# A change to a kernel

A Trainium2 kernel in Tile for eight cores. Each change is traced through the code before it is run; then its result is given, and at the end why.

## The inputs

From the reference program:

~~~python
D_MODEL = 1024
BATCH = 1
SEQ = 512
DEPTH = 2
N_MIXERS = 2
FOURIER_GROUPS = 4
FOURIER_GROUP_DIM = D_MODEL // FOURIER_GROUPS
RET_HEADS = 4
RET_QK_DIM = D_MODEL // RET_HEADS
RET_V_DIM = 2 * RET_QK_DIM
RET_CHUNK = 128
ROPE_BASE = 10000.0
D_FF = -(-8 * D_MODEL // (3 * 256)) * 256
EPS = 1e-6
kernel_name = "hybrid_fourier_retention_adaln_encoder"
_drawn_inputs = setup_float32
def setup_float32(seed: int = 0) -> dict:
    key = jax.random.key(0)
    ks = jax.random.split(key, 14)
    D, F = D_MODEL, D_FF
    n_four = len(range(0, DEPTH, N_MIXERS))
    n_ret = len(range(1, DEPTH, N_MIXERS))
    ret_in_w = 2 * RET_HEADS * RET_QK_DIM + 2 * RET_HEADS * RET_V_DIM
    ret_v_w = RET_HEADS * RET_V_DIM
    nrm = lambda k, shape, s: jax.random.normal(k, shape, jnp.float32) * s
    return {
        "x": nrm(ks[0], (BATCH, SEQ, D), 1.0),
        "c": nrm(ks[1], (BATCH, D), 1.0),
        "w_ada": nrm(ks[2], (DEPTH, D, 6 * D), 0.5 * D ** -0.5),
        "b_ada": nrm(ks[3], (DEPTH, 6 * D), 0.01),
        "norm_mix_g": 1.0 + nrm(ks[4], (DEPTH, D), 0.02),
        "norm_ffn_g": 1.0 + nrm(ks[5], (DEPTH, D), 0.02),
        "w_fourier_out": nrm(ks[6], (n_four, D, D), D ** -0.5),
        "w_ret_in": nrm(ks[7], (n_ret, D, ret_in_w), D ** -0.5),
        "w_ret_out": nrm(ks[8], (n_ret, ret_v_w, D), ret_v_w ** -0.5),
        "w_ffn_in": nrm(ks[9], (DEPTH, D, 2 * F), D ** -0.5),
        "w_ffn_out": nrm(ks[10], (DEPTH, F, D), F ** -0.5),
        "final_norm_g": 1.0 + nrm(ks[11], (D,), 0.02),
        "w_ada_final": nrm(ks[12], (D, 2 * D), 0.5 * D ** -0.5),
        "b_ada_final": nrm(ks[13], (2 * D,), 0.01),
    }
def setup_float32(seed=0):
    import zlib
    import numpy as np
    out = dict(_drawn_inputs(seed))
    spreads = {}
    factors = {'b_ada': 3.445,
     'norm_mix_g': 6.683,
     'norm_ffn_g': 6.915,
     'final_norm_g': 2.977,
     'b_ada_final': 4.284}
    for name, (base, spread) in spreads.items():
        noise = np.random.default_rng([zlib.crc32(name.encode()), seed]).standard_normal(out[name].shape)
        drawn = base * np.exp(spread * noise) if base else spread * noise
        out[name] = __import__('jax').numpy.asarray(drawn.astype(out[name].dtype))
    for name, factor in factors.items():
        out[name] = (out[name] * factor).astype(out[name].dtype)
    return out
def setup_inputs():
    return {k: jnp.asarray(v).astype(jnp.bfloat16) for k, v in setup_float32(0).items()}
~~~

## The kernel

This version passes the check below.

~~~python
from contextlib import ExitStack
import numpy as np
import ml_dtypes
import concourse.bass as bass
from concourse import mybir
from concourse.replica_groups import get_cc_xor_peer_info
BF = mybir.dt.bfloat16
F32 = mybir.dt.float32
I32 = mybir.dt.int32
ACT = mybir.ActivationFunctionType
ALU = mybir.AluOpType
GROUPS = [list(range(8))]
EPS = 1e-6
FT = [(0, 128), (128, 128), (256, 96)]
def input_shard_spec():
    all3 = ("core_a", "core_b", "hbm")
    return {
        "c": (None, all3),
        "x": (None, None, all3),
        "w_fourier_out": (None, ("core_a", "core_b"), None),
        "w_ada": (None, all3, None),
        "w_ada_final": (all3, None),
        "w_ffn_out": (None, all3, None),
        "w_ret_out": (None, ("core_a", "core_b"), None),
    }
def _tables():
    bf = ml_dtypes.bfloat16
    common = np.zeros((128, 128 + 2 * 514))
    common[:, 0:128] = np.eye(128)
    freq = np.concatenate([np.arange(0, 257, 2), np.arange(1, 256, 2)])
    th = 2 * np.pi * ((np.arange(256)[:, None] * freq[None, :]) % 512) / 512
    st = np.concatenate([np.cos(th), np.sin(th)], 1) / np.sqrt(512.0)
    common[:, 128:] = st.reshape(2, 128, 514).transpose(1, 0, 2).reshape(128, 1028)
    common = common.astype(bf)
    n = np.arange(256)
    ang = 2 * np.pi * ((n[:, None] * n[None, :]) % 256) / 256
    dft = np.stack([np.cos(ang), -np.sin(ang)], 0) / 16.0
    dft = dft.reshape(2, 2, 128, 2, 128).transpose(3, 2, 1, 0, 4).reshape(2, 128, 512).astype(bf)
    inv = 10000.0 ** (-np.arange(128) / 128.0)
    lgf = np.log1p(-np.exp2(-5.0 - np.arange(4)))
    lgb = lgf[::-1]
    mask = np.zeros((8, 128, 2, 4, 128))
    rope = np.zeros((8, 128, 2, 2, 128))
    j = np.arange(128)
    toks = lambda e, a: 64 * (j // 16) + 32 * a + 16 * e + j % 16
    for c in range(8):
        h, e = c // 2, c % 2
        for a in range(2):
            q = toks(e, a)
            for st, (sa, se) in enumerate([(0, e), (0, 1 - e), (1, e), (1, 1 - e)]):
                d = q[None, :] - toks(se, sa)[:, None]
                mask[c, :, a, st] = np.exp(np.abs(d) * np.where(d >= 0, lgf[h], lgb[h])) / 16.0
            rope[c, :, a, 0] = np.cos(q[None] * inv[:, None])
            rope[c, :, a, 1] = np.sin(q[None] * inv[:, None])
    rett = np.concatenate([mask.reshape(8, 128, 1024), rope.reshape(8, 128, 512)], 2).astype(bf)
    return common, dft, rett
def kernel(tc, ins, outs):
    nc = tc.nc
    out = outs[0]
    common_np, dft_np, ret_np = _tables()
    common_d = nc.inline_tensor(common_np, name="tab_common")
    dft_d = nc.inline_tensor(dft_np, name="tab_dft")
    ret_d = nc.inline_tensor(ret_np, name="tab_ret")
    with tc.sbuf_pool(name="sb", bufs=1) as sb, tc.sbuf_pool(name="xp", bufs=1) as xp, tc.sbuf_pool(
        name="wk", bufs=2
    ) as wk, tc.psum_pool(name="pm", bufs=5) as pmain, tc.psum_pool(name="pq", bufs=3) as psmall, ExitStack() as stack:
        T = lambda name, shape, dt=BF, tag=None: sb.tile(shape, dt, name=name, tag=tag or name)
        W = lambda name, shape, dt=BF, tag=None: wk.tile(shape, dt, name=name, tag=tag or name)
        PM = lambda shape, dt=F32: pmain.tile(shape, dt, name="psm", tag="m")
        PQ = lambda shape, dt=F32: psmall.tile(shape, dt, name="psq", tag="s")
        mm = nc.tensor.matmul
        V, A = nc.vector, nc.scalar
        def load(dst, src, on=None, eng=None):
            d = (eng or nc.sync).dma_start(out=dst, in_=src)
            if on is not None:
                after(d, on)
            return d
        def after(d, on):
            tc.add_manual_dep(
                d.ins, on.ins.name, mybir.DependencyInfo(mybir.DependencyClass.Sync, mybir.DependencyReason.DATA), reason="load order"
            )
        inflight = []
        def paced(dst, src, on):
            d = load(dst, src, on)
            if len(inflight) >= 3:
                after(d, inflight[-3])
            inflight.append(d)
        ada = [T(f"ada{l}", [128, 6144]) for l in range(2)]
        ccol = T("ccol", [128, 1])
        A.preload_act_table_set("silu_and_others")
        xg = T("xg", [128, 4, 128])
        load(xg[:], ins["x"][0].rearrange("(a p) d -> p a d", p=128))
        load(ccol[:], ins["c"][0].rearrange("(p o) -> p o", o=1), eng=nc.scalar)
        for o in (0, 1024):
            load(ada[0][:, o : o + 1024], ins["w_ada"][0, :, o : o + 1024])
        vec1 = T("vec1", [64, 128])
        vec2 = T("vec2", [88, 128])
        ident_t = T("ident_t", [128, 128])
        ident = ident_t[:]
        load(vec1[0:48, :], ins["b_ada"][0].rearrange("(a p) -> a p", p=128), eng=nc.scalar)
        load(ident_t[:], common_d[:, 0:128], eng=nc.scalar)
        load(vec1[48:64, :], ins["norm_mix_g"].rearrange("l (a p) -> (l a) p", p=128), eng=nc.gpsimd)
        load(vec2[0:48, :], ins["b_ada"][1].rearrange("(a p) -> a p", p=128), eng=nc.gpsimd)
        load(vec2[48:64, :], ins["norm_ffn_g"].rearrange("l (a p) -> (l a) p", p=128), eng=nc.gpsimd)
        load(vec2[64:80, :], ins["b_ada_final"].rearrange("(a p) -> a p", p=128), eng=nc.gpsimd)
        load(vec2[80:88, :], ins["final_norm_g"].rearrange("(a p) -> a p", p=128), eng=nc.gpsimd)
        wfo = T("wfo", [128, 2, 1024])
        wfo_src = ins["w_fourier_out"][0].rearrange("(a p) d -> p a d", p=128)
        load(wfo[:, :, 0:512], wfo_src[:, :, 0:512])
        pid = nc.sync.partition_id()
        hd = pid // 2
        dft_t = T("dft_t", [128, 2, 2, 128])
        seqt = T("seqt", [128, 2, 514])
        wfi, wfx = [], []
        for l in range(2):
            wfi.append(T(f"wfi{l}", [128, 2, 8, 352], tag=("wfi0", "ada0")[l]))
            wfx.append(T(f"wfx{l}", [128, 3, 1024], tag=f"wfx{l}"))
        wadaf = T("wadaf", [128, 2048], tag="wfx0")
        wq = T("wq", [128, 8, 256])
        wkk = T("wkk", [128, 8, 256])
        wv = T("wv", [128, 8, 512])
        wg = T("wg", [128, 8, 512])
        wro = T("wro", [128, 4, 1024], tag="wfi0")
        rett = T("rett", [128, 1536])
        rett_src = ret_d[bass.ds(pid, 1)].rearrange("o p f -> (o p) f")
        rsrc = ins["w_ret_in"][0].rearrange("(a p) f -> p a f", p=128)
        wsrc = ins["w_ret_out"][0].rearrange("(a p) d -> p a d", p=128)
        def load_ffn_in(l, t, on=None, k0=0, k1=8, load=load):
            src = ins["w_ffn_in"][l].rearrange("(a p) f -> p a f", p=128)
            load(wfi[l][:, t, k0:k1], src[:, k0:k1, bass.ds(pid * 352 + 2816 * t, 352)], on)
        def load_ffn_out(l, on=None, load=load):
            for m in range(2):
                load(wfx[l][:, m, :], ins["w_ffn_out"][l, 128 * m : 128 * m + 128, :], on)
            load(wfx[l][0:96, 2, :], ins["w_ffn_out"][l, 256:352, :], on)
        def load_wg(k, on):
            load(wg[:, k : k + 2], rsrc[:, k : k + 2, bass.ds(hd * 512 + 4096, 512)], on)
        def loads_after(stage, on):
            if stage == "ss":
                load(dft_t[:].rearrange("p k s i -> p (k s i)"), dft_d[bass.ds(pid % 2, 1)].rearrange("o p f -> (o p) f"), on)
                load(seqt[:], common_d[:, 128:1156].rearrange("p (k f) -> p k f", k=2))
                load(wfo[:, :, 512:1024], wfo_src[:, :, 512:1024])
            elif stage == "vec":
                load(ada[0][:, 2048:3072], ins["w_ada"][0, :, 2048:3072], on)
            elif stage == "msa":
                load(ada[0][:, 3072:4096], ins["w_ada"][0, :, 3072:4096], on)
            elif stage == "msb":
                load(ada[0][:, 4096:5120], ins["w_ada"][0, :, 4096:5120], on)
                load_ffn_in(0, 0, on, 0, 4)
            elif stage == "oa":
                load(ada[0][:, 5120:6144], ins["w_ada"][0, :, 5120:6144], on)
            elif stage == "oa2":
                load_ffn_in(0, 0, on, 4, 8)
                load_ffn_in(0, 1, on, 0, 2)
            elif stage == "ob":
                for k0, k1 in ((2, 5), (5, 8)):
                    load_ffn_in(0, 1, on, k0, k1)
            elif stage == "h0b":
                load_ffn_out(0, on)
                load(ada[1][:, 0:2048], ins["w_ada"][1, :, 0:2048], on)
            elif stage == "h0":
                load(wkk[:], rsrc[:, :, bass.ds(hd * 256 + 1024, 256)], on)
            elif stage == "y0a":
                load(wq[:], rsrc[:, :, bass.ds(hd * 256, 256)], on)
                for k in (0, 4):
                    load(wv[:, k : k + 4], rsrc[:, k : k + 4, bass.ds(hd * 512 + 2048, 512)], on)
                load_wg(0, on)
            elif stage == "hra":
                load(rett[:, 1024:1536], rett_src[:, 1024:1536], on)
            elif stage == "y0b":
                for k in (2, 4, 6):
                    load_wg(k, on)
            elif stage == "hr":
                for o in range(2048, 5120, 1024):
                    paced(ada[1][:, o : o + 1024], ins["w_ada"][1, :, o : o + 1024], on)
                paced(rett[:, 0:1024], rett_src[:, 0:1024], on)
                for k in range(4):
                    paced(wro[:, k], wsrc[:, k], on)
            elif stage == "kv":
                paced(ada[1][:, 5120:6144], ins["w_ada"][1, :, 5120:6144], on)
                for o in (0, 1024):
                    paced(wadaf[:, o : o + 1024], ins["w_ada_final"][:, o : o + 1024], on)
                for k in (0, 4):
                    load_ffn_in(1, 0, on, k, k + 4, paced)
            elif stage == "hf":
                for k in (0, 4):
                    load_ffn_in(1, 1, on, k, k + 4)
            elif stage == "rrb":
                load_ffn_out(1, on)
        warm_t = T("warm_t", [128, 512])
        V.memset(warm_t[:], 0.0)
        ones = T("ones", [128, 128])
        V.memset(ones[:], 1.0 / 1024.0)
        ones2 = T("ones2", [128, 128])
        V.memset(ones2[:], 1.0 / 512.0)
        epsc = T("epsc", [128, 1], F32)
        V.memset(epsc[:], EPS)
        X = lambda name, shape, dt=BF: xp.tile(shape, dt, name=name)
        ssx = X("ssx", [128, 8, 4], F32)
        xx = X("xx", [128, 8, 64])
        mra = [X("mra0", [128, 8, 2], F32), X("mra1", [128, 8, 16], F32)]
        mrg = [X(f"mrg{i}", [128, 8, 8], F32) for i in range(2)]
        mrs = X("mrs", [128, 8, 16], F32)
        mrb1 = X("mrb1", [128, 8, 24], F32)
        mrc1 = X("mrc1", [128, 8, 24], F32)
        hx = {n: [[X(f"{n}{a}{h}", [128, 8, 4, 32]) for h in range(2)] for a in range(2)] for n in ("h0_", "hr_", "hf_")}
        yx = {n: [[X(f"{n}{a}{h}", [128, 8, 128]) for h in range(2)] for a in range(2)] for n in ("ym_", "y0_", "y1_")}
        for n, a in (("ym_", 0), ("y1_", 1)):
            yx[n][a][1:] = [X(f"{n}{a}{h}", [128, 8, 64]) for h in (1, 2)]
        rr = [[X(f"rr{a}{h}", [128, 8, 64]) for h in range(2)] for a in range(2)]
        kp = [X(f"kp{a}", [128, 256]) for a in range(2)]
        vp = [X(f"vp{a}", [128, 512]) for a in range(2)]
        fx = [X(f"fin{a}", [128, 8, 256]) for a in range(2)]
        pairs = sum(hx.values(), []) + sum(yx.values(), []) + rr
        dsts = [ssx, xx] + mra + mrg + [mrs, mrb1, mrc1] + sum(pairs, []) + kp + vp + fx
        shared = [["h0_10", "h0_11"], ["hf_10", "hf_11"], ["fin0", "fin0b"], ["kp0", "vp0", "vp1", "kp1"]]
        names = [d.name for d in dsts] + [f.name + "b" for f in fx]
        group_of = {n: g for g in shared for n in g}
        first_of = {n: group_of[n][0] if n in group_of else n for n in names}
        firsts = sorted(set(first_of.values()), key=names.index)
        cc = stack.enter_context(tc.collective(replica_groups=GROUPS, shared_outs=[d[:] for d in dsts], sems=len(firsts)))
        sem_of = {n: cc.sems[firsts.index(first_of[n])] for n in names}
        sent = {}
        def arrives(key, inc, view):
            g = group_of.get(key, [key])
            sent[key] = (inc, view)
            if key == g[-1]:
                cc.wait_inc(sem_of[key], sum(sent[n][0] for n in g), acquire=[sent[n][1] for n in g])
        def exchange(dst, src, **pat):
            view, key = dst if isinstance(dst, tuple) else (dst[:], dst.name)
            arrives(key, cc.remote_dma_broadcast_einops(view, src[:], remote_sem=sem_of[key], **pat), view)
        def gather(dst, src):
            exchange(dst, src, repeat="R p f -> S p R f")
        def alltoall(dst, src):
            exchange(dst, src, rearrange="R P S F -> S P R F")
        def to_peer(dst, src):
            sem = sem_of[dst.name]
            for arm in tc.SwitchCoreId([mybir.EngineType.Pool], n=512):
                p = get_cc_xor_peer_info(arm.logical, 1, node_id_4=arm.node_id_4)
                cc.remote_dma(
                    dst[:], src[:], remote_sem=sem, pid=p.peer_pid, routing_id=p.peer_routing_id, dma_engine_mask=p.peer_dma_mask
                )
            arrives(dst.name, 16, dst[:])
        stack.enter_context(
            tc.manual_schedule(engines={mybir.EngineType.PE, mybir.EngineType.Activation, mybir.EngineType.DVE})
        )
        voff = (nc.vector.partition_id() % 2) * 16
        def warm(n):
            p = PM([128, 256])
            for _ in range(n):
                mm(p[:], lhsT=warm_t[:, 0:128], rhs=warm_t[:, 0:256], start=True, stop=True)
        def table_log():
            A.preload_act_table_set("natural_log_exp_and_others")
        def table_silu():
            A.preload_act_table_set("silu_and_others")
        def rsqrt(x, v, scale=1.0):
            A.activation(out=x[:], in_=v[:], func=ACT.Ln, scale=scale, bias=epsc[:, 0:1])
            A.activation(out=x[:], in_=x[:], func=ACT.Exp, scale=-0.5)
        warm(18)
        csil = T("csil", [128, 1])
        def partial_mods(n, parts):
            pr = PQ([128, n])
            cols = [w[:, o : o + 128] for w in parts for o in range(0, w.shape[1], 128)]
            for m, w in enumerate(cols):
                mm(pr[:, m : m + 1], lhsT=w, rhs=csil[:], start=True, stop=True)
            return pr
        def mods(recv, parts, bias):
            n = recv.shape[2]
            s = T("s_" + recv.name, [128, n], F32)
            i = V.tensor_add(out=s[:], in0=partial_mods(n, parts)[:], in1=bias)
            gather(recv, s)
            return i
        def mod_sum(dst, recv):
            return V.tensor_reduce(out=dst, in_=recv.rearrange("p r m -> p m r"), axis=mybir.AxisListType.X, op=ALU.add)
        ss = T("ss", [128, 4], F32)
        for t in range(4):
            if t < 2:
                junk = W("junk", [128, 128], tag="t1")
                A.activation(out=junk[:], in_=xg[:, t, :], func=ACT.Square, accum_out=ss[:, t : t + 1])
            else:
                junk = W("junkv", [128, 128], tag="sq")
                last = V.scalar_tensor_tensor(
                    out=junk[:], in0=xg[:, t, :], scalar=1.0, in1=xg[:, t, :], op0=ALU.mult, op1=ALU.mult, accum_out=ss[:, t : t + 1]
                )
        gather(ssx, ss)
        loads_after("ss", last)
        A.activation(out=csil[:], in_=ccol[:], func=ACT.Silu)
        table_log()
        pvec = PM([128, 64], BF)
        nc.tensor.transpose(pvec[:], vec1[:], ident[0:64, 0:64])
        pm0 = partial_mods(16, [ada[0][:, 0:2048]])
        px = PM([128, 512], BF)
        for t in range(4):
            nc.tensor.transpose(px[:, 128 * t : 128 * t + 128], xg[:, t, :], ident)
        xsend = T("xsend", [128, 8, 64])
        r = T("r", [128, 4], F32)
        mod_sum(r[:], ssx[:])
        negr = T("negr", [128, 4], F32)
        rsqrt(r, r, 1.0 / 1024.0)
        vt = T("vt", [128, 152], F32)
        vb = T("vb", [128, 152], F32)
        vt1, vt2 = vt[:, 0:128], vt[:, 128:152]
        def vectors(o, p):
            cols = slice(o, o + p.shape[1])
            V.tensor_copy(out=vt[:, cols], in_=p[:])
            V.tensor_scalar(out=vb[:, cols], in0=vt[:, cols], scalar1=0.125, scalar2=None, op0=ALU.mult)
        vectors(0, pvec)
        vbg = T("vbg", [128, 8], F32)
        loads_after("vec", V.scalar_tensor_tensor(out=vbg[:], in0=vb[:, 8:16], scalar=0.125, in1=vt1[:, 48:56], op0=ALU.add, op1=ALU.mult))
        s0 = T("s0", [128, 8, 2], F32)
        t0 = T("t0", [128, 8], F32)
        V.tensor_tensor(out=t0[:], in0=pm0[:, 8:16], in1=vt1[:, 48:56], op=ALU.mult)
        V.tensor_add(out=s0[:, :, 0], in0=pm0[:, 0:8], in1=vb[:, 0:8])
        last = V.tensor_add(out=s0[:, :, 1], in0=t0[:], in1=vbg[:])
        alltoall(mra[0], s0)
        loads_after("msa", last)
        V.tensor_scalar(out=negr[:], in0=r[:], scalar1=-1.0, scalar2=None, op0=ALU.mult)
        xs = T("xs", [128, 6, 128])
        for i, k in enumerate([0, 1, 2, 3, 2, 3]):
            f = (r if i < 4 else negr)[:, k : k + 1]
            if i in (0, 1, 2):
                A.activation(out=xs[:, i, :], in_=xg[:, k, :], func=ACT.Copy, scale=f)
            else:
                V.tensor_scalar(out=xs[:, i, :], in0=xg[:, k, :], scalar1=f, scalar2=None, op0=ALU.mult)
        fold = T("fold", [128, 2, 1024])
        def fold_mm(s, o):
            p = PM([128, 512])
            for k in range(2):
                mm(p[:], lhsT=dft_t[:, k, s, :], rhs=wfo[:, k, 512 * o : 512 * o + 512], start=(k == 0), stop=(k == 1))
            return fold[:, s, 512 * o : 512 * o + 512], p[:]
        for s in range(2):
            dst, src = fold_mm(s, 0)
            A.copy(out=dst, in_=src)
        A.copy(out=xsend[:].rearrange("p s t -> p (s t)"), in_=px[:])
        alltoall(xx, xsend)
        mod0 = T("mod0", [128, 48], F32)
        mod1 = T("mod1", [128, 48], F32)
        modf = T("modf", [128, 16], F32)
        def gs_of(name, sc, ng):
            g = T(name, [128, 8], F32)
            V.scalar_tensor_tensor(out=g[:], in0=sc, scalar=1.0, in1=ng, op0=ALU.add, op1=ALU.mult)
            return g
        ps = []
        for s in range(2):
            p = PM([128, 258])
            for par, (o, n) in enumerate([(0, 129), (129, 128)]):
                for k in range(4):
                    mm(
                        p[:, o : o + n], lhsT=xs[:, k + 2 * par * (k // 2), :], rhs=seqt[:, k % 2, 257 * s + o : 257 * s + o + n],
                        start=(k == 0), stop=(k == 3),
                    )
            ps.append(p)
        shg = T("shg", [128, 4], F32)
        mod_sum(shg[:, 0:2], mra[0][:])
        V.tensor_scalar(out=shg[:, 2:3], in0=shg[:, 1:2], scalar1=-1.0, scalar2=None, op0=ALU.mult)
        folds = [fold_mm(0, 1)]
        pm0 = partial_mods(8, [ada[0][:, 2048:3072]])
        folds.append(fold_mm(1, 1))
        sg0 = T("s_mrg0", [128, 8], F32)
        pvec = PQ([128, 88], BF)
        nc.tensor.transpose(pvec[:], vec2[:], ident[0:88, 0:88])
        gm = T("gm", [128, 2, 512])
        part = lambda v, a: v.rearrange("p b (r a i) -> p b r a i", r=4, a=2)[:, :, :, a, :]
        direct = lambda s, a: part(ps[s][:, 0:258].rearrange("p (b i) -> p b i", b=2)[:, :, 0:128], a)
        mirror = lambda s, a: part(ps[s][:, 1:257].rearrange("p (b i) -> p b i", b=2)[:, :, ::-1], a)
        lower = lambda s, a: part(gm[:, s, 0:256].rearrange("p (i b) -> p b i", b=2), a)
        upper = lambda s, a: part(gm[:, s, 256:512].rearrange("p (i b) -> p b i", b=2), a)
        for a in range(2):
            V.tensor_scalar(out=lower(0, a), in0=direct(0, a), scalar1=shg[:, 1:2], scalar2=None, op0=ALU.mult)
            if a == 0:
                A.activation(out=lower(1, a), in_=direct(1, a), func=ACT.Copy, scale=shg[:, 1:2])
                V.scalar_tensor_tensor(
                    out=gm[:, 0, 0:1], in0=shg[:, 0:1], scalar=512.0**0.5, in1=gm[:, 0, 0:1], op0=ALU.mult, op1=ALU.add
                )
            V.tensor_scalar(out=upper(0, a), in0=mirror(0, a), scalar1=shg[:, 1:2], scalar2=None, op0=ALU.mult)
            if a == 0:
                loads_after("msb", V.tensor_add(out=sg0[:], in0=pm0[:], in1=vb[:, 16:24]))
                gather(mrg[0], sg0)
            if a == 0:
                A.activation(out=upper(1, a), in_=mirror(1, a), func=ACT.Copy, scale=shg[:, 2:3])
                for dst, src in folds:
                    A.copy(out=dst, in_=src)
            else:
                V.tensor_scalar(out=lower(1, a), in0=direct(1, a), scalar1=shg[:, 1:2], scalar2=None, op0=ALU.mult)
                V.tensor_scalar(out=upper(1, a), in0=mirror(1, a), scalar1=shg[:, 2:3], scalar2=None, op0=ALU.mult)
        mod_sum(mod0[:, 16:24], mrg[0][:])
        vectors(64, pvec)
        vbb = T("vbb", [128, 48], F32)
        identf = T("identf", [128, 128], F32)
        gmt = gm[:].rearrange("p s (r a t) -> p s r a t", r=8, a=2)
        def fourier_out(a, c0=0, c1=8):
            ends = (3, 5, 7) if a == 0 else (3, 7)
            for c in range(c0, c1):
                p = PM([128, 8, 32])
                for s in range(2):
                    mm(p[:], lhsT=fold[:, s, 128 * c : 128 * c + 128], rhs=gmt[:, s, :, a, :], start=(s == 0), stop=(s == 1))
                if c == 0 or c - 1 in ends:
                    c0, n = c, min(e for e in ends if e >= c) + 1 - c
                    ysend = W(f"ysend{n}", [128, 8, n, 32], tag="ysend" if n == 4 else "ysend2")
                if c % 2 == 0:
                    i = V.tensor_scalar(out=ysend[:, :, c - c0, :], in0=p[:], scalar1=mod0[:, 16 + c : 17 + c], scalar2=None, op0=ALU.mult)
                else:
                    i = A.activation(out=ysend[:, :, c - c0, :], in_=p[:], func=ACT.Copy, scale=mod0[:, 16 + c : 17 + c])
                if c in ends:
                    alltoall(yx["ym_"][a][ends.index(c)], ysend[:].rearrange("p s c t -> p s (c t)"))
            return i
        loads_after("oa", fourier_out(0))
        mods(mrs, [ada[0][:, 3072:5120]], vb[:, 24:40])
        loads_after("oa2", fourier_out(1, 0, 4))
        xr = [T("xr0", [128, 8, 32], F32), T("xr1", [128, 8, 32], F32)]
        bc = lambda v, n=8: v.unsqueeze(2).to_broadcast([128, n, 32])
        PC = [slice(0, 4), slice(4, 8)]
        class Norm:
            def __init__(self, a, gs, sh, name):
                self.a, self.gs, self.sh, self.name = a, gs, sh, name
                self.src = self.sq = self.t1 = None
            def begin(self, first=None):
                self.p = [PQ([128, 4, 32]) for _ in range(2)]
                self.src = self.p
                if first is not None:
                    for h in range(2):
                        mm(self.p[h][:], lhsT=ident, rhs=first[:, PC[h], 32 * self.a : 32 * self.a + 32], start=True, stop=False)
                    return
                flat = lambda t: t.rearrange("p c t -> p (c t)")
                for h in range(2):
                    mm(flat(self.p[h][:]), lhsT=identf[:], rhs=flat(xr[self.a][:, PC[h], :]), start=True, stop=False)
            def reduce(self, slots, h):
                p = PQ([128, 4, 32]) if self.src is None else self.p[h]
                parts = slots(p[:], h)
                for i, (dst, s) in enumerate(parts):
                    mm(dst, lhsT=ident, rhs=s, start=(i == 0 and self.src is None), stop=(i == len(parts) - 1))
                if self.src is None:
                    V.tensor_add(out=xr[self.a][:, PC[h], :], in0=p[:], in1=xr[self.a][:, PC[h], :])
            def piece(self, h):
                return xr[self.a][:, PC[h], :] if self.src is None else self.p[h][:]
            def reduce_dve(self, recv, h, first=None):
                t = W("ysum", [128, 128], F32, tag="t1")
                if recv[h].shape[2] == 64:
                    for e in range(2):
                        V.tensor_reduce(
                            out=t[:].rearrange("p (c e t) -> p e c t", c=4, e=2)[:, e], axis=mybir.AxisListType.X, op=ALU.add,
                            in_=recv[h][:].rearrange("p (i e) (c t) -> p e c t i", e=2, c=4)[:, e],
                        )
                else:
                    V.tensor_reduce(out=t[:], in_=recv[h][:].rearrange("p r f -> p f r"), axis=mybir.AxisListType.X, op=ALU.add)
                v = xr[self.a][:, PC[h], :]
                return V.tensor_add(out=v, in0=t[:].rearrange("p (c t) -> p c t", c=4), in1=v if first is None else first)
            def square(self, h):
                if self.sq is None:
                    self.sq = W("sq", [128, 11, 32])
                return A.activation(out=self.sq[:, PC[h], :], in_=self.piece(h), func=ACT.Square)
            def scale(self, h):
                if self.t1 is None:
                    self.t1 = W("t1", [128, 8, 32], F32)
                return V.tensor_tensor(out=self.t1[:, PC[h], :], in0=self.piece(h), in1=bc(self.gs[:, PC[h]], 4), op=ALU.mult)
            def mean(self, h):
                if h == 0:
                    self.pn = PQ([128, 32])
                for c in range(4 * h, 4 * h + 4):
                    mm(self.pn[:], lhsT=ones[:], rhs=self.sq[:, c, :], start=(c == 0), stop=(c == 7))
            def rstd(self):
                self.r = W("rstd", [128, 32], F32)
                rsqrt(self.r, self.pn)
            def keep(self):
                for h in range(2):
                    A.copy(out=xr[self.a][:, PC[h], :], in_=self.p[h][:])
            def times_r(self, h, src):
                n = src.shape[1] if h is None else 4
                sl = slice(0, 8) if h is None else PC[h]
                V.tensor_tensor(out=self.t1[:, sl, :], in0=src[:, sl, :], in1=self.r[:].unsqueeze(1).to_broadcast([128, n, 32]), op=ALU.mult)
            def send(self, dst, halves=(0, 1)):
                if 0 in halves:
                    self.h = W(self.name, [128, 8, 32])
                for h in halves:
                    self.times_r(h, self.t1)
                    i = V.tensor_tensor(out=self.h[:, PC[h], :], in0=self.t1[:, PC[h], :], in1=bc(self.sh[:, PC[h]], 4), op=ALU.add)
                    d = dst[h]
                    gather((d[:].rearrange("p r c t -> p r (c t)"), d.name), self.h[:, PC[h], :].rearrange("p c t -> p (c t)"))
                return i
            def square_out(self, h):
                self.square(h)
                if h == 0:
                    return A.activation(out=self.sq[:, 8:11, :], in_=self.piece(0)[:, 0:3, :], func=ACT.Square)
            def scale_out(self, h):
                if h == 0:
                    self.tb = W("fin", [128, 8, 32])
                V.tensor_tensor(
                    out=self.tb[:].rearrange("p (j q) t -> p q j t", j=2)[:, 2 * h : 2 * h + 2],
                    in0=self.piece(h).rearrange("p (q j) t -> p q j t", j=2),
                    in1=self.gs[:, PC[h]].rearrange("p (q j) -> p q j", j=2).unsqueeze(3).to_broadcast([128, 2, 2, 32]), op=ALU.mult,
                )
            def mean_out(self):
                pn = PQ([128, 1])
                for i in range(8):
                    mm(pn[:], lhsT=self.sq[:, i : i + 4, :].rearrange("p c t -> p (c t)"), rhs=ones[:, 0:1], start=(i == 0), stop=(i == 7))
                self.r = W("rout", [128, 1], F32)
                rsqrt(self.r, pn)
            def rows(self):
                self.pt = PQ([128, 2, 128], BF)
                for j in range(2):
                    nc.tensor.transpose(self.pt[:, j, :], self.tb[:, 4 * j : 4 * j + 4, :].rearrange("p q t -> p (q t)"), ident)
            def send_out(self):
                fsend = W("fsend", [128, 256])
                for h in range(2):
                    part = slice(64 * h, 64 * h + 64)
                    V.scalar_tensor_tensor(
                        out=fsend[part], in0=self.pt[part].rearrange("p j f -> p (j f)"), scalar=self.r[part, 0:1],
                        in1=shrows[part], op0=ALU.mult, op1=ALU.add,
                    )
                    gather((fx[self.a][part], fx[self.a].name + "b" * h), fsend[part])
        def slots_y(recv):
            def slots(p, h):
                if h == 0 or len(recv) == 2:
                    return [(p.rearrange("p c t -> p (c t)"), recv[h][:, r, :]) for r in range(8)]
                return [(p[:, 2 * i - 2 : 2 * i, :].rearrange("p c t -> p (c t)"), recv[i][:, r, :]) for i in (1, 2) for r in range(8)]
            return slots
        def slots_r(recv):
            return lambda p, h: [(p[:, :, 16 * e : 16 * e + 16], recv[h][:, 2 * i + e, :]) for e in range(2) for i in range(4)]
        gs_ffn0 = T("gs_ffn0", [128, 8], F32)
        nh0 = [Norm(a, gs_ffn0[:], mod0[:, 24:32], "hsend") for a in range(2)]
        n = nh0[0]
        n.begin(xx)
        ym = slots_y(yx["ym_"][0])
        for h in range(2):
            n.reduce(ym, h)
            n.square(h)
            if h == 0:
                mod_sum(mod0[:, 24:40], mrs[:])
                V.scalar_tensor_tensor(
                    out=gs_ffn0[:], in0=mod0[:, 32:40], scalar=1.0, in1=vt1[:, 112:120], op0=ALU.add, op1=ALU.mult
                )
            n.scale(h)
        for h in range(2):
            n.mean(h)
        n.rstd()
        n.send(hx["h0_"][0])
        n.keep()
        loads_after("ob", fourier_out(1, 4, 8))
        mods(mrg[1], [ada[0][:, 5120:6144]], vb[:, 40:48])
        warm(10)
        table_silu()
        def norm_b_sum(h):
            i = nh0[1].reduce_dve(yx["ym_"][1], h, xx[:, PC[h], 32:64])
            nh0[1].square(h)
            nh0[1].scale(h)
            return i
        def norm_b_rstd():
            for h in range(2):
                nh0[1].mean(h)
            nh0[1].rstd()
            table_silu()
        def late_vectors():
            A.copy(out=identf[:], in_=ident)
            V.tensor_copy(out=vbb[:, 0:32], in_=vb[:, 80:112])
            V.tensor_copy(out=vbb[:, 32:48], in_=vb[:, 128:144])
        def ffn_half(l, a, hh, gate, evac, hooks):
            hook = lambda key: [f() for f in hooks.get(key, [])]
            act = W("act", [128, 3, 256])
            sg = W("sg", [128, 3, 256])
            tiles = {}
            def tile_in(t, m, halves):
                o, n = FT[m]
                if (t, m) not in tiles:
                    tiles[t, m] = PM([128, 256])
                p = tiles[t, m]
                for k in range(8):
                    if k // 4 in halves:
                        mm(p[0:n, :], lhsT=wfi[l][:, t, k, o : o + n], rhs=hh[k // 4][:, :, k % 4, :], start=(k == 0), stop=(k == 7))
                return p[0:n, :]
            if a == 0:
                for m in range(3):
                    tile_in(0, m, (0,))
            hook("H")
            for m, (o, n) in enumerate(FT):
                A.activation(out=sg[0:n, m, :], in_=tile_in(0, m, (1,) if a == 0 else (0, 1)), func=ACT.Silu)
                hook(f"G{m}")
            for m, (o, n) in enumerate(FT):
                V.tensor_tensor(out=act[0:n, m, :], in0=tile_in(1, m, (0, 1)), in1=sg[0:n, m, :], op=ALU.mult)
                hook(f"U{m}")
            pos = {}
            def tile_out(c, ms):
                if c not in pos:
                    pos[c] = PM([128, 256])
                for m in ms:
                    n = FT[m][1]
                    mm(pos[c][:], lhsT=wfx[l][0:n, m, 128 * c : 128 * c + 128], rhs=act[0:n, m, :], start=(m == 0), stop=(m == 2))
            halved = l == 1 and a == 1
            ends = (3, 5, 7) if halved else (3, 7)
            for c in range(3):
                tile_out(c, (0, 1))
            for c in range(8):
                if halved and c == 7:
                    for i in range(2):
                        p = PM([128, 128])
                        cols = slice(128 * i, 128 * i + 128)
                        for m in range(3):
                            n = FT[m][1]
                            mm(p[:], lhsT=wfx[l][0:n, m, 896:1024], rhs=act[0:n, m, cols], start=(m == 0), stop=(m == 2))
                        dst, src = ysend[:, 4 * i : 4 * i + 4, 1, :], p[:].rearrange("p (s t) -> p s t", s=4)
                        if i == 0:
                            last = A.activation(out=dst, in_=src, func=ACT.Copy, scale=gate[:, 7:8])
                        else:
                            last = V.tensor_scalar(out=dst, in0=src, scalar1=gate[:, 7:8], scalar2=None, op0=ALU.mult)
                    alltoall(yx["y1_"][1][2], ysend[:].rearrange("p s c t -> p s (c t)"))
                    continue
                tile_out(c, (2,) if c < 3 else (0, 1, 2))
                if c == 0 or c - 1 in ends:
                    c0, nc_ = c, min(e for e in ends if e >= c) + 1 - c
                    ysend = W(f"ysend{nc_}", [128, 8, nc_, 32], tag="ysend" if nc_ == 4 else "ysend2")
                src = pos[c][:].rearrange("p (s t) -> p s t", s=8)
                if evac[c] == "V":
                    last = V.tensor_scalar(out=ysend[:, :, c - c0, :], in0=src, scalar1=gate[:, c : c + 1], scalar2=None, op0=ALU.mult)
                else:
                    last = A.activation(out=ysend[:, :, c - c0, :], in_=src, func=ACT.Copy, scale=gate[:, c : c + 1])
                hook(f"O{c}")
                if c in ends:
                    alltoall(yx[("y0_", "y1_")[l]][a][ends.index(c)], ysend[:].rearrange("p s c t -> p s (c t)"))
            return last
        nr = [Norm(a, None, mod1[:, 0:8], "hsend") for a in range(2)]
        h0 = hx["h0_"]
        both = lambda f: [lambda: f(0), lambda: f(1)]
        hooks = {
            "H": [lambda: loads_after("h0b", norm_b_sum(0))],
            "G2": [lambda: norm_b_sum(1), table_log],
            "U0": [norm_b_rstd, lambda: mod_sum(mod0[:, 40:48], mrg[1][:])],
            "U1": [lambda: nh0[1].send(hx["h0_"][1], (0,))],
            "U2": [lambda: loads_after("h0", nh0[1].send(hx["h0_"][1], (1,)))],
            "O4": [late_vectors],
            "O6": [lambda: mods(mra[1], [ada[1][:, 0:2048]], vb[:, 64:80])],
        }
        last = ffn_half(0, 0, h0[0], mod0[:, 40:48], "VAVAVAVA", hooks)
        loads_after("y0a", last)
        def mix1():
            mod_sum(mod1[:, 0:16], mra[1][:])
            g = gs_of("gs_mix1", mod1[:, 8:16], vt1[:, 56:64])
            for n in nr:
                n.gs = g[:]
        hr = hx["hr_"]
        hq = [T(f"hq{a}", [128, 8, 128], tag=("hq0", "gm")[a]) for a in range(2)]
        def own_tokens(a):
            for h in range(2):
                V.tensor_copy(
                    out=hq[a][:, PC[h], :].rearrange("p c (r t) -> p c r t", r=8),
                    in_=hr[a][h][:, :, :, bass.ds(voff, 16)].rearrange("p r c t -> p c r t"),
                )
        y0a, y0b = yx["y0_"]
        hooks = {
            "G0": [lambda: nr[0].reduce_dve(y0a, 0)],
            "G1": [lambda: nr[0].reduce_dve(y0a, 1), mix1],
            "G2": [table_log, *both(nr[0].square), *both(nr[0].scale)],
            "U1": [*both(nr[0].mean), nr[0].rstd, lambda: nr[0].send(hr[0], (0,))],
            "U2": [lambda: loads_after("hra", nr[0].send(hr[0], (1,)))],
            "O4": [lambda: own_tokens(0)],
        }
        loads_after("y0b", ffn_half(0, 1, h0[1], mod0[:, 40:48], "VAVAVAVA", hooks))
        ko = [T(f"ko{a}", [128, 256]) for a in range(2)]
        qT = [T(f"qT{a}", [128, 2, 128]) for a in range(2)]
        vo = [T(f"vo{a}", [128, 512]) for a in range(2)]
        sgT = [T(f"sgT{a}", [128, 4, 128]) for a in range(2)]
        mask = rett[:, 0:1024].rearrange("p (a j t) -> p a j t", a=2, j=4)
        rope = rett[:, 1024:1536].rearrange("p (a s t) -> p a s t", a=2, s=2)
        def proj(a, w, fs=(0, 1), p=None):
            p = p or PM([128, 2, 128])
            for f in fs:
                for k in range(8):
                    mm(p[:, f, :], lhsT=w[:, k, 128 * f : 128 * f + 128], rhs=hq[a][:, k, :], start=(k == 0), stop=(k == 7))
            return p
        def rotate(a, p, dst):
            t1 = W("rt1", [128, 2, 128])
            t2 = W("rt2", [128, 2, 128])
            V.tensor_tensor(out=t1[:], in0=p[:], in1=rope[:, a, 0, :].unsqueeze(1).to_broadcast([128, 2, 128]), op=ALU.mult)
            V.tensor_tensor(out=t2[:], in0=p[:], in1=rope[:, a, 1, :].unsqueeze(1).to_broadcast([128, 2, 128]), op=ALU.mult)
            V.tensor_sub(out=dst[:, 0, :], in0=t1[:, 0, :], in1=t2[:, 1, :])
            return V.tensor_add(out=dst[:, 1, :], in0=t2[:, 0, :], in1=t1[:, 1, :])
        def rotate_k(a, p):
            return rotate(a, p, ko[a][:].rearrange("p (f t) -> p f t", f=2))
        pv = [None, None]
        def proj_v(a, k0, k1):
            if k0 == 0:
                pv[a] = PM([128, 512])
            for k in range(k0, k1):
                mm(pv[a][:], lhsT=hq[a][:, k, :], rhs=wv[:, k, :], start=(k == 0), stop=(k == 7))
        def store_v(a):
            junk = W("junkv", [128, 512], tag="rsend")
            nmean = W("nmean", [128, 2], F32)
            A.activation(out=junk[:], in_=pv[a][:], func=ACT.Copy, accum_out=nmean[:, 0:1])
            A.activation(out=nmean[:, 1:2], in_=nmean[:, 0:1], func=ACT.Copy, scale=-1.0 / 512.0)
            A.activation(out=vo[a][:], in_=pv[a][:], func=ACT.Identity, bias=nmean[:, 1:2])
            to_peer(vp[a], vo[a])
        def proj_g(a, d0, d1):
            p = PM([128, d1 - d0, 128])
            for d in range(d0, d1):
                for k in range(8):
                    mm(p[:, d - d0, :], lhsT=wg[:, k, 128 * d : 128 * d + 128], rhs=hq[a][:, k, :], start=(k == 0), stop=(k == 7))
            A.activation(out=sgT[a][:, d0:d1, :], in_=p[:], func=ACT.Silu)
        ksrc = [ko[0], kp[0], ko[1], kp[1]]
        vsrc = [vo[0], vp[0], vo[1], vp[1]]
        sc = [T(f"sc{a}", [128, 4, 128]) for a in range(2)]
        z = [T(f"z{a}", [128, 4, 128]) for a in range(2)]
        ysq = [T(f"ysq{a}", [128, 4, 128]) for a in range(2)]
        gr = [T(f"gr{a}", [128, 128], F32) for a in range(2)]
        def scores(a):
            for i in range(2):
                p = PM([128, 2, 128])
                for j in range(2):
                    for f in range(2):
                        mm(p[:, j, :], lhsT=ksrc[2 * i + j][:, 128 * f : 128 * f + 128], rhs=qT[a][:, f, :], start=(f == 0), stop=(f == 1))
                V.tensor_tensor(out=sc[a][:, 2 * i : 2 * i + 2, :], in0=p[:], in1=mask[:, a, 2 * i : 2 * i + 2], op=ALU.mult)
        def attend(a, e):
            p = PM([128, 2, 128])
            for i in range(2):
                for j in range(2):
                    o = 128 * (2 * e + j)
                    for st in (2 * i, 2 * i + 1):
                        mm(
                            p[:, j, :], lhsT=vsrc[st][:, o : o + 128], rhs=sc[a][:, st, :],
                            start=(j == 0 and st == 0), stop=(j == 1 and st == 3),
                        )
            return p
        def gated(a, e, p):
            if a * e == 1:
                V.tensor_tensor(out=z[a][:, 2 * e : 2 * e + 2, :], in0=p[:], in1=sgT[a][:, 2 * e : 2 * e + 2, :], op=ALU.mult)
            A.activation(out=ysq[a][:, 2 * e : 2 * e + 2, :], in_=p[:], func=ACT.Square)
            if a * e == 0:
                V.tensor_tensor(out=z[a][:, 2 * e : 2 * e + 2, :], in0=p[:], in1=sgT[a][:, 2 * e : 2 * e + 2, :], op=ALU.mult)
        def group_var(a):
            pvar = PQ([128, 128])
            for d in range(4):
                mm(pvar[:], lhsT=ones2[:], rhs=ysq[a][:, d, :], start=(d == 0), stop=(d == 3))
            rsqrt(gr[a], pvar)
        def ret_out(a, between):
            po = {}
            def tile_mm(c, ds=range(4)):
                if c not in po:
                    po[c] = PM([128, 2, 128])
                for j in range(2):
                    for d in ds:
                        o = 128 * (c + j)
                        mm(po[c][:, j, :], lhsT=wro[:, d, o : o + 128], rhs=z[a][:, d, :], start=(j == 0 and d == 0), stop=(j == 1 and d == 3))
            for c in range(0, 8, 2):
                if c > 2:
                    tile_mm(c)
                if c == 0:
                    for ds in ((0, 1), (2, 3)):
                        tile_mm(0, ds)
                        tile_mm(2, ds)
                    between()
                if c % 4 == 0:
                    rsend = W("rsend", [128, 8, 4, 16])
                for j in range(2):
                    i = V.scalar_tensor_tensor(
                        out=rsend[:, :, c % 4 + j, :], in0=po[c][:, j, :].rearrange("p (s t) -> p s t", s=8), scalar=mod1[:, 16 + c + j : 17 + c + j],
                        in1=gr[a][:].rearrange("p (s t) -> p s t", s=8), op0=ALU.mult, op1=ALU.mult,
                    )
                if c % 4 == 2:
                    alltoall(rr[a][c // 4], rsend[:].rearrange("p s c t -> p s (c t)"))
            return i
        pk = proj(0, wkk)
        pq = proj(0, wq)
        nr[1].reduce_dve(y0b, 0)
        nr[1].square(0)
        nr[1].reduce(slots_y(y0b), 1)
        nr[1].square(1)
        nr[1].scale(0)
        nr[1].scale(1)
        rotate_k(0, pk)
        proj_v(0, 0, 6)
        for h in range(2):
            nr[1].mean(h)
        proj_v(0, 6, 8)
        nr[1].rstd()
        loads_after("hr", nr[1].send(hr[1]))
        to_peer(kp[0], ko[0])
        rotate(0, pq, qT[0])
        table_silu()
        store_v(0)
        proj_g(0, 0, 4)
        own_tokens(1)
        proj_v(1, 0, 8)
        store_v(1)
        loads_after("kv", rotate_k(1, proj(1, wkk)))
        to_peer(kp[1], ko[1])
        rotate(1, proj(1, wq), qT[1])
        proj_g(1, 0, 4)
        table_log()
        scores(0)
        mods(mrb1, [ada[1][:, 2048:5120]], vbb[:, 0:24])
        nf = [Norm(a, None, mod1[:, 24:32], "hsend") for a in range(2)]
        for e in range(2):
            gated(0, e, attend(0, e))
        nf[0].begin()
        mod_sum(mod1[:, 16:40], mrb1[:])
        group_var(0)
        ret_out(0, lambda: None)
        scores(1)
        gs_ffn1 = gs_of("gs_ffn1", mod1[:, 32:40], vt1[:, 120:128])
        for n in nf:
            n.gs = gs_ffn1[:]
        mods(mrc1, [ada[1][:, 5120:6144], wadaf[:]], vbb[:, 24:48])
        gated(1, 0, attend(1, 0))
        r0 = slots_r(rr[0])
        for h in range(2):
            nf[0].reduce(r0, h)
            nf[0].square(h)
            nf[0].scale(h)
        p = attend(1, 1)
        for h in range(2):
            nf[0].mean(h)
        nf[0].rstd()
        gated(1, 1, p)
        mod_sum(mod1[:, 40:48], mrc1[:, :, 0:8])
        loads_after("hf", nf[0].send(hx["hf_"][0]))
        shb = T("shb", [128, 2, 2, 4, 32])
        rest = T("sh_rest", [128, 8], F32)
        spread = lambda v: v.rearrange("p (q j) -> p j q", j=2).unsqueeze(3).to_broadcast([128, 2, 4, 32])
        shrows = T("shrows", [128, 256], F32)
        gs_fin = T("gs_fin", [128, 8], F32)
        def last_mods():
            mod_sum(modf[:], mrc1[:, :, 8:24])
            V.scalar_tensor_tensor(out=gs_fin[:], in0=modf[:, 8:16], scalar=1.0, in1=vt2[:, 16:24], op0=ALU.add, op1=ALU.mult)
            V.tensor_copy(out=shb[:, 0], in_=spread(modf[:, 0:8]))
            V.tensor_sub(out=rest[:].rearrange("p (q j) -> p j q", j=2), in0=modf[:, 0:8].rearrange("p (q j) -> p j q", j=2), in1=shb[:, 0, :, :, 0])
            V.tensor_copy(out=shb[:, 1], in_=spread(rest[:]))
        def between():
            group_var(1)
            nf[0].keep()
            table_silu()
        loads_after("rrb", ret_out(1, between))
        last_mods()
        def shift_rows():
            ps = PQ([128, 2, 128])
            for j in range(2):
                for i in range(2):
                    mm(ps[:, j, :], lhsT=shb[:, i, j].rearrange("p q t -> p (q t)"), rhs=ident, start=(i == 0), stop=(i == 1))
            A.copy(out=shrows[:], in_=ps[:].rearrange("p j f -> p (j f)"))
        fin = [Norm(a, gs_fin[:], modf[:, 0:8], "fin") for a in range(2)]
        hf = hx["hf_"]
        hooks = {
            "G2": [*both(lambda h: nf[1].reduce_dve(rr[1], h)), *both(nf[1].square), table_log, *both(nf[1].scale)],
            "U2": [*both(nf[1].mean), nf[1].rstd, lambda: nf[1].send(hf[1])],
            "O5": [table_silu],
        }
        ffn_half(1, 0, hf[0], mod1[:, 40:48], "AAVAVAVA", hooks)
        dst_rows = out[0].rearrange("(r a t) (q f) -> a q t r f", r=8, a=2, t=32, q=4)
        def store_rows(a, h):
            for q in (2 * h, 2 * h + 1):
                eng = nc.sync if a == 0 or q % 2 == 0 else nc.scalar
                load(dst_rows[a, q], fx[a][32 * q : 32 * q + 32, :, :], last if a == 0 else None, eng)
        hooks = {
            "G0": [shift_rows],
            "G2": [table_log, *both(lambda h: fin[0].reduce_dve(yx["y1_"][0], h))],
            "U0": [*both(fin[0].square_out), *both(fin[0].scale_out)],
            "U1": [fin[0].rows, fin[0].mean_out],
            "U2": [fin[0].send_out],
        }
        last = ffn_half(1, 1, hf[1], mod1[:, 40:48], "AAAAAVAV", hooks)
        fin[1].begin()
        warm(3)
        y1b = slots_y(yx["y1_"][1])
        for h in range(2):
            fin[1].reduce(y1b, h)
            fin[1].square_out(h)
            fin[1].scale_out(h)
        fin[1].mean_out()
        fin[1].rows()
        fin[1].send_out()
        for a in range(2):
            for h in range(2):
                store_rows(a, h)
~~~

## The check

Each version is built for the chip and then run in the instruction-level simulator with its race detector on. The run must end, and the outputs must be finite and agree with the reference within bounds. A version can fail by a data race, a semaphore race, a deadlock, NaN or inf, wrong values, a read of memory that it has not written, or a refusal by the build. The simulator fills memory that was never written with NaN and refuses most reads of bytes that still belong to an earlier tile. Tile gives a tile its slot at its first write; tiles of one tag take their slots in the order in which the code first writes them, while other ready work may be reordered; a deadlock over slots is found when the kernel is built.

## Change 1, to the kernel above

~~~diff
--- before.py
+++ after.py
@@ -243,7 +243,7 @@
         stack.enter_context(
             tc.manual_schedule(engines={mybir.EngineType.PE, mybir.EngineType.Activation, mybir.EngineType.DVE})
         )
-        voff = (nc.vector.partition_id() % 2) * 16
+        toff = (nc.tensor.partition_id() % 2) * 16
         def warm(n):
             p = PM([128, 256])
             for _ in range(n):
@@ -635,13 +635,8 @@
             for n in nr:
                 n.gs = g[:]
         hr = hx["hr_"]
-        hq = [T(f"hq{a}", [128, 8, 128], tag=("hq0", "gm")[a]) for a in range(2)]
-        def own_tokens(a):
-            for h in range(2):
-                V.tensor_copy(
-                    out=hq[a][:, PC[h], :].rearrange("p c (r t) -> p c r t", r=8),
-                    in_=hr[a][h][:, :, :, bass.ds(voff, 16)].rearrange("p r c t -> p c r t"),
-                )
+        def own(hh, k):
+            return hh[k // 4][:, :, k % 4, bass.ds(toff, 16)]
         y0a, y0b = yx["y0_"]
         hooks = {
             "G0": [lambda: nr[0].reduce_dve(y0a, 0)],
@@ -649,7 +644,6 @@
             "G2": [table_log, *both(nr[0].square), *both(nr[0].scale)],
             "U1": [*both(nr[0].mean), nr[0].rstd, lambda: nr[0].send(hr[0], (0,))],
             "U2": [lambda: loads_after("hra", nr[0].send(hr[0], (1,)))],
-            "O4": [lambda: own_tokens(0)],
         }
         loads_after("y0b", ffn_half(0, 1, h0[1], mod0[:, 40:48], "VAVAVAVA", hooks))
         ko = [T(f"ko{a}", [128, 256]) for a in range(2)]
@@ -662,7 +656,7 @@
             p = p or PM([128, 2, 128])
             for f in fs:
                 for k in range(8):
-                    mm(p[:, f, :], lhsT=w[:, k, 128 * f : 128 * f + 128], rhs=hq[a][:, k, :], start=(k == 0), stop=(k == 7))
+                    mm(p[:, f, :], lhsT=w[:, k, 128 * f : 128 * f + 128], rhs=own(hr[a], k), start=(k == 0), stop=(k == 7))
             return p
         def rotate(a, p, dst):
             t1 = W("rt1", [128, 2, 128])
@@ -678,7 +672,7 @@
             if k0 == 0:
                 pv[a] = PM([128, 512])
             for k in range(k0, k1):
-                mm(pv[a][:], lhsT=hq[a][:, k, :], rhs=wv[:, k, :], start=(k == 0), stop=(k == 7))
+                mm(pv[a][:], lhsT=own(hr[a], k), rhs=wv[:, k, :], start=(k == 0), stop=(k == 7))
         def store_v(a):
             junk = W("junkv", [128, 512], tag="rsend")
             nmean = W("nmean", [128, 2], F32)
@@ -690,7 +684,7 @@
             p = PM([128, d1 - d0, 128])
             for d in range(d0, d1):
                 for k in range(8):
-                    mm(p[:, d - d0, :], lhsT=wg[:, k, 128 * d : 128 * d + 128], rhs=hq[a][:, k, :], start=(k == 0), stop=(k == 7))
+                    mm(p[:, d - d0, :], lhsT=wg[:, k, 128 * d : 128 * d + 128], rhs=own(hr[a], k), start=(k == 0), stop=(k == 7))
             A.activation(out=sgT[a][:, d0:d1, :], in_=p[:], func=ACT.Silu)
         ksrc = [ko[0], kp[0], ko[1], kp[1]]
         vsrc = [vo[0], vp[0], vo[1], vp[1]]
@@ -774,7 +768,6 @@
         table_silu()
         store_v(0)
         proj_g(0, 0, 4)
-        own_tokens(1)
         proj_v(1, 0, 8)
         store_v(1)
         loads_after("kv", rotate_k(1, proj(1, wkk)))
~~~

### Trace

1. The diff, in order.
 - `voff` on the Vector queue becomes `toff = (nc.tensor.partition_id() % 2) * 16` on the TensorE queue, values 0 or 16.
 - The two `hq` tiles (tags `hq0` and `gm`) and `own_tokens` go. `own(hh, k)` returns the view `hh[k // 4][:, :, k % 4, bass.ds(toff, 16)]`.
 - The `"O4"` hook leaves the second half of layer 0.
 - `proj` and `proj_g` take `rhs=own(hr[a], k)`, and `proj_v` takes it as `lhsT`.
 - The call `own_tokens(1)` between `proj_g(0, 0, 4)` and `proj_v(1, 0, 8)` goes.
 - No PSUM shape, semaphore or send is edited.

2. Are any old names left? `voff` was read only in `own_tokens`. `own_tokens` was called in the `"O4"` hook and before `proj_v(1, 0, 8)`, and both calls are removed. `hq` was read in `proj`, `proj_v` and `proj_g`, and all three are rewritten. `own` is a closure over `toff`, which is defined before any call. Nothing dangles.

3. Do the elements match? A tile `hr[a][h]` is `[128, 8, 4, 32]`: sender r, chunk c, token t. Its row is 1024 elements, with r stepping 128, c stepping 32 and t stepping 1.
 - For k=0 the view is tile 0 at offset 0 + toff, with pattern [128, 8], [1, 16].
 - For k=5 it is tile 1 at 32 + toff. For k=7 it is tile 1 at 96 + toff.
 - The farthest element is 7·128 + 96 + 16 + 15 = 1023, the last of the row.
 - The old copy placed element (r, t) in column r·16 + t of `hq[a][:, k, :]`. The view streams r outer and t inner, giving the same column order.
 - The table's `toks` is `64 * (j // 16) + 32 * a + 16 * e + j % 16`, with e = c % 2. This agrees with toff = 16·(core % 2).
 Values are the same bf16 numbers, since the old copy was bf16 to bf16.

4. Is the view legal as a moving operand? It has 8·16 = 128 columns, and the output `p[:, f, :]` has 128. A three-dimensional `rhs` against a flat output already occurs in `tile_in`: `hh[k // 4][:, :, k % 4, :]` is `[128, 8, 32]` against `p[0:n, :]` of 256. Dim 0 covers 128 partitions and later dims step inside the row, as the Trainium skill's SBUF page requires. An offset of 16 bf16 elements is 32 bytes, so the start is aligned to the element.

5. Is it legal as the stationary operand in `proj_v`? It has 128 columns, within the array, and the output `pv[a]` is `[128, 512]`, one full bank. Other stationary operands here are written as two-dimensional slices or flattened by `rearrange`; this one cannot be flattened, as 16 elements run and then the step is 128. The skill's SBUF page describes an operand as one start address and step/count pairs in a four-dimensional layout, and its measurements include TensorE's stationary operand with a later step. Two free dims therefore have an encoding. The weight-load table speaks of four chunks of 32 columns, packed or strided; a chunk here is two runs of 16, so chunk starts lie 256 elements apart, which is regular and well inside 16 bits. Whether the builder insists on a flat `lhsT` is not printed, so a residue of doubt stays.

6. Is a register offset on TensorE allowed? The value comes from that engine's own `partition_id`, so it is not borrowed from another engine's register. The expression form is the one used for `voff`, and it is made at the same place after `manual_schedule`. One runtime value serves all the matmuls. No printed rule forbids a dynamic start in a matmul operand. The skill does not discuss the case beyond saying that register-held starts escape the static alignment assert, and the start here is aligned anyway.

7. Who writes the bytes before the first read? `hr_0*` is filled by `gather` inside `nr[0].send(hr[0], (0,))` at `"U1"` and `(1,)` at `"U2"`. `hr_1*` is filled by `nr[1].send(hr[1])`. Each calls `arrives`, whose `cc.wait_inc(..., acquire=[...])` names the whole received view. None of the `hr_` names is in `shared`, so each tile has its own semaphore and a single wait. The consumer moves from DVE to TensorE. TensorE already consumes received tiles directly in `tile_in` (`h0_`, `hf_`) and in `slots_y`, so the acquire is followed by a tracked read on that engine. The dynamic slice is inside the acquired view. The ordering closes through the tracked dependency rather than through the removed copy.

8. Could a later write hit `hr` while matmuls still read it? `X` gives each name its own tag in a pool of one buffer, and each `hr_` tile is a `dsts` entry written by one exchange. Reads extend to `proj_g(1, 0, 4)`, later than the copies did, yet no second writer appears. The window is longer and empty.

9. Could TensorE now block a send it is itself needed for? `proj(0, wkk)` comes after the whole `ffn_half(0, 1, ...)`, whose `"U1"` and `"U2"` hooks issued `mean`, `rstd` and both sends. For a=1, the first use is `proj_v(1, 0, 8)`. Before it on the queue stand both `nr[1].mean(h)` calls, `proj_v(0, 6, 8)` and `proj_g(0, 0, 4)`. The send then needs only ScalarE `rstd`, DVE work and Pool, none waiting on a later matmul. All cores run the same order, so the gather completes. DVE waits for less than before, as its wait on `hr[1]` disappears. No cycle forms.

10. Slots and PSUM: the `m` tiles are requested in the same order with the same evacuations, so five slots serve as before. Tag `gm` now holds only the Fourier tile, and `hq0` vanishes, so SBUF use shrinks. Accumulation flags k=0 and k=7 are untouched; in `proj` one group for f closes before the next opens in that bank.

11. Weighing: data, order, bounds and waits all close. The riskiest new access is `lhsT=own(hr[a], k)`, a two-run-dimension stationary operand at a register offset. It is closed by the operand encoding in step 5 and by the acquire in `arrives`. The remaining risk is a build refusal over that operand. The forecast is a pass.

Verdict before the run: it passes the check (chance of passing: 70 in 100).

### Result

The version was refused by the build.

~~~text
AssertionError: matmul: the stationary operand (lhsT) lowers to [[1024, 128], [128, 8], [1, 16]], which must be a [K, M] pattern with exactly one free dimension (got 3 dims including the partition dim); slice or rearrange lhsT so its free dims merge (the compiler back end: "RHS AP can only have one free dimension")
~~~

## Why change 1 failed

Another version passed the same check. Against the failing version:

~~~diff
--- before.py
+++ after.py
@@ -243,6 +243,7 @@
         stack.enter_context(
             tc.manual_schedule(engines={mybir.EngineType.PE, mybir.EngineType.Activation, mybir.EngineType.DVE})
         )
+        voff = (nc.vector.partition_id() % 2) * 16
         toff = (nc.tensor.partition_id() % 2) * 16
         def warm(n):
             p = PM([128, 256])
@@ -637,6 +638,13 @@
         hr = hx["hr_"]
         def own(hh, k):
             return hh[k // 4][:, :, k % 4, bass.ds(toff, 16)]
+        hq = [T(f"hq{a}", [128, 8, 128], tag=("hq0", "gm")[a]) for a in range(2)]
+        def own_tokens(a):
+            for h in range(2):
+                V.tensor_copy(
+                    out=hq[a][:, PC[h], :].rearrange("p c (r t) -> p c r t", r=8),
+                    in_=hr[a][h][:, :, :, bass.ds(voff, 16)].rearrange("p r c t -> p c r t"),
+                )
         y0a, y0b = yx["y0_"]
         hooks = {
             "G0": [lambda: nr[0].reduce_dve(y0a, 0)],
@@ -644,6 +652,7 @@
             "G2": [table_log, *both(nr[0].square), *both(nr[0].scale)],
             "U1": [*both(nr[0].mean), nr[0].rstd, lambda: nr[0].send(hr[0], (0,))],
             "U2": [lambda: loads_after("hra", nr[0].send(hr[0], (1,)))],
+            "O4": [lambda: own_tokens(0)],
         }
         loads_after("y0b", ffn_half(0, 1, h0[1], mod0[:, 40:48], "VAVAVAVA", hooks))
         ko = [T(f"ko{a}", [128, 256]) for a in range(2)]
@@ -672,7 +681,7 @@
             if k0 == 0:
                 pv[a] = PM([128, 512])
             for k in range(k0, k1):
-                mm(pv[a][:], lhsT=own(hr[a], k), rhs=wv[:, k, :], start=(k == 0), stop=(k == 7))
+                mm(pv[a][:], lhsT=hq[a][:, k, :], rhs=wv[:, k, :], start=(k == 0), stop=(k == 7))
         def store_v(a):
             junk = W("junkv", [128, 512], tag="rsend")
             nmean = W("nmean", [128, 2], F32)
@@ -768,9 +777,11 @@
         table_silu()
         store_v(0)
         proj_g(0, 0, 4)
+        own_tokens(1)
+        pk = proj(1, wkk)
         proj_v(1, 0, 8)
+        loads_after("kv", rotate_k(1, pk))
         store_v(1)
-        loads_after("kv", rotate_k(1, proj(1, wkk)))
         to_peer(kp[1], ko[1])
         rotate(1, proj(1, wq), qT[1])
         proj_g(1, 0, 4)
~~~

The build refuses the stationary operand in `proj_v`: `mm(pv[a][:], lhsT=own(hr[a], k), rhs=wv[:, k, :], ...)`.

`own` returns `hh[k // 4][:, :, k % 4, bass.ds(toff, 16)]` from a tile `[128, 8, 4, 32]`. A partition row holds 8·4·32 = 1024 elements and one sender's block 4·32 = 128, so the view is `[[1024, 128], [128, 8], [1, 16]]`, as the message prints. The two free dims would merge only if the outer step were 16. It is 128, so a partition dim and two free dims remain. The rule is the message's: `lhsT` must be a [K, M] pattern "with exactly one free dimension".

The same view as `rhs` in `proj` and `proj_g` is not what the message names, and the passing version keeps it there.

The repair's deciding line is `lhsT=hq[a][:, k, :]`, one run of 128 elements. It needs `hq`, `own_tokens`, `voff`, the `"O4"` hook and `own_tokens(1)` back, to gather the eight runs of 16 into one row before the load. That cures the operand itself. Drawing `pk = proj(1, wkk)` ahead of `proj_v(1, 0, 8)` only reorders work.

On a chip. The build refuses this version, so no program exists and nothing reaches a chip.

The trace in hindsight. Step 5 went wrong. It reached the exact operand, saw that it "cannot be flattened", then reasoned "Two free dims therefore have an encoding" and left only "a residue of doubt". It took the general four-dimensional layout, and the SBUF page's measured stationary operand with a later step, as permission for two free dims here. The builder is stricter, and where the page seems wider the message decides this build.

The printed code hinted at it: every other `lhsT` has one free dim or is flattened, such as `self.sq[:, i : i + 4, :].rearrange("p c t -> p (c t)")` and `shb[:, i, j].rearrange("p q t -> p (q t)")`, while `rhs` is often left with two. The weight-load table that step 5 cites gives its fast weight load a single column step, which runs of 16 spaced by 128 do not have; step 5 looked only at the chunk starts, 256 elements apart, and called them "regular".

Step 11 said the encoding closed the access, though step 5 had not closed it. Step 4's moving operand and step 6's register offset were accepted in the passing version.

To carry over. When a matmul's stationary operand, outside `perf_mode=DoubleRow`, is moved from a packed copy to a strided view, multiply out its free dims: unless they merge into one step and count, the build refuses it, even where the same view is accepted as the moving operand.
